# A change to a kernel

A Trainium2 kernel in raw Bass. Each change is traced through the code before it is run; then its result is given, and at the end why.

## The inputs

From the reference program:

~~~python
D_MODEL = 1024
BATCH = 1
SEQ = 256
DEPTH = 2
N_MIXERS = 2
EPS = 1e-6
ML_H = 4
ML_DV = 2 * D_MODEL // ML_H
ML_DQK = ML_DV // 2
ML_QK = ML_H * ML_DQK
ML_V = ML_H * ML_DV
ML_PROJ = 2 * ML_QK + 2 * ML_V + 2 * ML_H
ML_CHUNK = 64
CONV_K = 4
DA_DH = 64
DA_DV = 2 * DA_DH
DA_H = D_MODEL // DA_DV
DA_QK = DA_H * 2 * DA_DH
DA_PROJ = 2 * DA_QK + DA_H * DA_DV
DA_EPS = 1e-5
Q_BLOCK = 128
N_GROUPS = 4
EXPERTS_PER_GROUP = 8
N_EXPERTS = N_GROUPS * EXPERTS_PER_GROUP
TOP_K_IN_GROUP = 2
D_EXPERT = D_MODEL // 4
TOK_BLOCK = 128
kernel_name = 'hybrid_mlstm_diffattn_hmoe'
_drawn_inputs = setup_inputs
def setup_inputs(seed: int = 0) -> dict:
    key = jax.random.key(seed)
    ks = jax.random.split(key, 32)
    n_a = (DEPTH + 1) // 2
    n_b = DEPTH // 2
    D = D_MODEL
    def nrm(k, shape, scale):
        return jax.random.normal(k, shape, jnp.float32) * scale
    return {
        'x': nrm(ks[0], (BATCH, SEQ, D), 1.0),
        'norm_mix': 1.0 + nrm(ks[1], (DEPTH, D), 0.01),
        'norm_ffn': 1.0 + nrm(ks[2], (DEPTH, D), 0.01),
        'ml_w_in': nrm(ks[3], (n_a, D, ML_PROJ), D ** -0.5),
        'ml_conv': nrm(ks[4], (n_a, CONV_K, 2 * ML_QK), 0.5),
        'ml_b_i': nrm(ks[5], (n_a, ML_H), 0.1),
        'ml_b_f': jnp.linspace(3.0, 6.0, ML_H)[None, :] + nrm(ks[6], (n_a, ML_H), 0.01),
        'ml_norm': 1.0 + nrm(ks[7], (n_a, ML_V), 0.01),
        'ml_w_out': nrm(ks[8], (n_a, ML_V, D), ML_V ** -0.5),
        'da_w_in': nrm(ks[9], (n_b, D, DA_PROJ), D ** -0.5),
        'da_lq1': nrm(ks[10], (n_b, DA_DH), 0.1),
        'da_lk1': nrm(ks[11], (n_b, DA_DH), 0.1),
        'da_lq2': nrm(ks[12], (n_b, DA_DH), 0.1),
        'da_lk2': nrm(ks[13], (n_b, DA_DH), 0.1),
        'da_norm': 1.0 + nrm(ks[14], (n_b, DA_DV), 0.01),
        'da_w_out': nrm(ks[15], (n_b, DA_H * DA_DV, D), (DA_H * DA_DV) ** -0.5),
        'moe_w_group': nrm(ks[16], (DEPTH, D, N_GROUPS), D ** -0.5),
        'moe_b_group': nrm(ks[17], (DEPTH, N_GROUPS), 0.01),
        'moe_w_expert': nrm(ks[18], (DEPTH, D, N_EXPERTS), D ** -0.5),
        'moe_b_expert': nrm(ks[19], (DEPTH, N_EXPERTS), 0.01),
        'moe_w_gu': nrm(ks[20], (DEPTH, N_EXPERTS, D, 2 * D_EXPERT), D ** -0.5),
        'moe_w_down': nrm(ks[21], (DEPTH, N_EXPERTS, D_EXPERT, D), D_EXPERT ** -0.5),
        'final_norm': 1.0 + nrm(ks[22], (D,), 0.01),
    }
def setup_inputs(seed=0):
    import zlib
    import numpy as np
    out = dict(_drawn_inputs(seed))
    spreads = {}
    factors = {'ml_b_i': 64.0,
     'ml_norm': 12.755,
     'da_lq1': 6.59,
     'da_norm': 31.059,
     'moe_b_group': 26.403,
     'moe_b_expert': 10.792,
     'final_norm': 30.831,
     'norm_ffn': 6.371}
    for name, (base, spread) in spreads.items():
        noise = np.random.default_rng([zlib.crc32(name.encode()), seed]).standard_normal(out[name].shape)
        drawn = base * np.exp(spread * noise) if base else spread * noise
        out[name] = __import__('jax').numpy.asarray(drawn.astype(out[name].dtype))
    for name, factor in factors.items():
        out[name] = (out[name] * factor).astype(out[name].dtype)
    return out
~~~

## The kernel

This version passes the check below. Parts that the changes do not touch are left out, as marked.

~~~python
import math
from collections import deque
from contextlib import ExitStack
import concourse.bass as bass
from concourse import mybir
F32 = mybir.dt.float32
F32R = mybir.dt.float32r
BF16 = mybir.dt.bfloat16
I32 = mybir.dt.int32
U32 = mybir.dt.uint32
ALU = mybir.AluOpType
ACT = mybir.ActivationFunctionType
AX_X = mybir.AxisListType.X
P = 128
D = 1024
T = 256
NT = T // P
DC = D // P
EPS = 1e-6
HM = 4
# ... lines 21 to 26 left out
HA = 8
DH = 64
DVA = 128
# ... lines 30 to 41 left out
SPARE = 2
SPARE_COL = (5120, 7168)
# ... lines 44 to 50 stand in the diff
SCORES_AT = (3, 8, 12, 16, 18, 21, 24, 26)
TURN_AT = (8, 12, 16, 18, 21, 24, 26, 29)
VALUES_AT = (25, 27, 28, 30)
VALUE_BANK = (7, 7, 7, 7, 7, 0, 1, 2)
# ... lines 55 to 57 left out
XS = NPOS + W_TOP
UE = 3
U_ML_IN = 24
U_ML_OUT = 8
U_MOE = UE * 44
# ... lines 63 to 66 left out
U0_DA_IN = U0_MOE0 + U_MOE
# ... lines 68 to 70 left out
SPLIT0 = {"ml_in": 0, "ml_out": U_ML_IN}
# ... lines 72 to 78 left out
PART_W = 32
COL_RUNS = ((0, 0, N_RANK), (32, 0, N_WIDE), (64, 0, 1))
N_RANKED = sum(hi - lo for _, lo, hi in COL_RUNS)
C_RANKED = N_KEPT
# ... lines 83 to 86 left out
    at = C_RANKED
# ... lines 88 to 94 left out
        self.slot, self.col, self.first = slot, col, first
# ... lines 96 to 107 left out
SLOT_COL = []
PARTS = []
# ... lines 110 to 127 left out
N_PART = len(PARTS)
# ... lines 129 to 153 left out
C_DAN = C_MLN + VC
N_COLS = C_DAN + 1
def program(nc, x, norm_mix, norm_ffn, ml_w_in, ml_conv, ml_b_i, ml_b_f, ml_norm, ml_w_out,
# ... lines 157 to 159 left out
    with ExitStack() as ctx:
        def sb(name, shape, dt=F32):
            return ctx.enter_context(nc.sbuf_tensor(name, shape, dt))
        def sem(name):
            return ctx.enter_context(nc.semaphore(name))
        ring = sb("ring", [P, RING, UNIT])
        xres = sb("xres", [P, NT, D])
        xTh = sb("xTh", [P, DC, T], F32R)
# ... lines 168 to 174 stand in the diff
        vA = big[:, 4096:6144].rearrange("p (i v) -> p i v", i=NT)
        Xs = big[:, 0:DC * XS].rearrange("p (c s) -> p c s", c=DC)
        xrT = big[:, 0:2048].rearrange("p (c t) -> p c t", c=DC)
        sq_out = big[:, 2048:3072]
        xn = big[:, 6144:8192].rearrange("p (i d) -> p i d", i=NT)
# ... lines 180 to 182 left out
        wk = sb("wk", [P, 2304])
# ... lines 184 to 214 left out
        ident = sb("ident", [P, P])
# ... lines 216 to 222 left out
        earlier = sb("earlier", [E, E])
        expert_col = sb("expert_col", [E, 1])
        warm_in = sb("warm_in", [P, 1])
        warm_out = sb("warm_out", [P, 1])
        par_rows = sb("par_rows", [N_COLS, P])
        par = sb("par", [P, N_COLS])
# ... lines 229 to 236 stand in the diff
        hit = wh[:, 2:4, :]
        hit_1 = wl[:, 2:4, :]
        yh = wh[:, 0, :]
        yl = wl[:, 0, :]
        gT = wk[0:2 * HM, 2048:2048 + T]
# ... lines 242 to 246 left out
        st = sb("st", [P, 64])
# ... lines 248 to 257 left out
        ps = ctx.enter_context(nc.psum_tensor("ps", [P, 8, 512], F32))
# ... lines 259 to 261 left out
        chunk_used = sem("chunk_used")
# ... lines 263 to 274 left out
        put_mm = sem("put_mm")
# ... lines 276 to 292 left out
        xh_ready = sem("xh_ready")
        xl_ready = sem("xl_ready")
        gates_sel = sem("gates_sel")
        gates_copied = sem("gates_copied")
# ... lines 297 to 300 left out
        hit_ready = sem("hit_ready")
        gath_mm = sem("gath_mm")
# ... lines 303 to 308 stand in the diff
        act_warm = sem("act_warm")
        warm_ready = sem("warm_ready")
# ... lines 311 to 317 left out
        par_loaded = sem("par_loaded")
        consts_loaded = sem("consts_loaded")
        tables_made = sem("tables_made")
        pool_step = sem("pool_step")
        par_T = sem("par_T")
        par_ready = sem("par_ready")
        act_step = sem("act_step")
        dve_step = sem("dve_step")
# ... lines 326 to 332 stand in the diff
        gate_exp = sem("gate_exp")
        gate_pre = sem("gate_pre")
# ... lines 335 to 340 left out
        qk_ready = sem("qk_ready")
        vo_read = sem("vo_read")
# ... lines 343 to 355 left out
        res_done = sem("res_done")
# ... lines 357 to 372 left out
        g_fin_loaded = sem("g_fin_loaded")
        out_ready = sem("out_ready")
        out_stored = sem("out_stored")
# ... lines 376 to 379 left out
        def unit(u):
            p = PLACE[u]
            if p < RING:
                return ring[:, p, :]
            return big[:, SPARE_COL[p - RING]:SPARE_COL[p - RING] + UNIT]
        def loaded(u):
            return unit_loaded[PLACE[u]]
        def unit_is_there(eng, u):
            eng.wait_ge(loaded(u), 16 * NTH[u])
# ... lines 389 to 413 left out
        def _(sp):
# ... lines 415 to 458 left out
            for layer in range(2):
                sp.dma_start(w_rout[:, layer, :, E:], moe_w_group[layer].rearrange("(p c) g -> p c g", c=DC)).then_inc(consts_loaded, 16)
                sp.dma_start(w_rout[:, layer, :, 0:E], moe_w_expert[layer].rearrange("(p c) g -> p c g", c=DC)).then_inc(consts_loaded, 16)
                for i in range(NT):
                    sp.dma_start(b_rout[:, layer, i, E:], moe_b_group[layer:layer + 1, :].to_broadcast([P, G])).then_inc(consts_loaded, 16)
                    sp.dma_start(b_rout[:, layer, i, 0:E], moe_b_expert[layer:layer + 1, :].to_broadcast([P, E])).then_inc(consts_loaded, 16)
            for n, src in enumerate((da_lq1, da_lk1, da_lq2, da_lk2)):
                sp.dma_start(lam_in[:, n, :], src.to_broadcast([P, DH])).then_inc(consts_loaded, 16)
# ... lines 467 to 473 left out
            slot, k = UNITS_IN_ORDER[last - U0_MOE1]
# ... lines 475 to 483 stand in the diff
            pool.dma_start(par_rows[C_MLN:C_DAN, :], ml_norm[0].rearrange("(c p) -> c p", p=P)).then_inc(par_loaded, 16)
            pool.dma_start(par_rows[C_DAN:N_COLS, :], da_norm).then_inc(par_loaded, 16)
            nc.gpsimd.memset(warm_in[:], 1.0).then_inc(warm_ready, 1)
            steps = [0]
            def done(ins):
                steps[0] += 1
                ins.then_inc(pool_step, 1)
                pool.wait_ge(pool_step, steps[0])
# ... lines 492 to 532 left out
            at = 0
# ... lines 534 to 543 left out
            for layer in range(2):
# ... lines 545 to 548 left out
                pool.wait_ge(squares, NT * (2 * layer + 2))
# ... lines 550 to 552 left out
        def _(act):
            warmed = [0]
            def warm(func):
                if warmed[0]:
# ... lines 557 to 578 stand in the diff
                nc.scalar.copy(wh[:, c % BUFS, :], src).then_inc(h_made, 1)
            def first_h(u0, ch0, n=BUFS):
                unit_is_there(act, u0)
                for c in range(n):
                    make_h(ch0 + c, c, unit(u0)[:, c * CH:(c + 1) * CH])
            def output(u0, ch0, chunks, T0, n, g_cols):
                def pair(b):
                    act.wait_ge(y_T, T0 // 2 + b + 1)
                    for c in (2 * b, 2 * b + 1):
                        nc.scalar.mul(xTh[:, c % DC, :], ps[:, 4 + b % 4, c % 2 * T:(c % 2 + 1) * T], g_cols(c)).then_inc(yh_ready, 1)
                for b in range(4):
                    pair(b)
                for c in range(BUFS, 2 * chunks):
                    if c % 4 == 0:
                        unit_is_there(act, u0 + c // 4)
# ... lines 594 to 601 stand in the diff
                    make_h(ch0 + 8 * nb + c, c, unit(u)[:, c % 4 * CH:(c % 4 + 1) * CH])
                    if nb and c in AFTER:
# ... lines 604 to 613 stand in the diff
                    act.wait_ge(chunk_used, 8 * (nb + 1))
                    if c >= 2:
                        act.wait_ge(qk_ready, c - 1)
                    w = par[:, C_CONV + (TAPS - 1) * QC + c:C_CONV + (TAPS - 1) * QC + c + 1]
                    nc.scalar.mul(conv_u[:, c % 2, :], ps[:, c % 8, 0:T], w).then_inc(conv_tap, 1)
                if 0 < c <= QC:
                    act.wait_ge(conv_done, c)
                    nc.scalar.activation(qkT[:, c - 1, :], conv_u[:, (c - 1) % 2, :], ACT.Silu).then_inc(qk_ready, 1)
                if nb >= 4 and k % 2 == 0:
                    b, i = (nb - 4) % 4, k // 2
                    act.wait_ge(chunk_used, 8 * (nb + 1))
                    src = ps[:, (2 * b + i) % 8, :]
                    if nb < 8:
# ... lines 627 to 635 stand in the diff
                if nb == 6:
                    act.wait_ge(gate_pre, 1)
                    nc.scalar.activation(gr[:, 2, :], gr[:, 1, :], ACT.Exp, scale=-1.0).then_inc(act_step, 1)
                    act.wait_ge(act_step, 1)
                    nc.scalar.activation(gr[:, 3, :], gr[:, 2, :], ACT.Ln, bias=1.0).then_inc(gate_exp, 1)
                if nb == 8:
                    act.wait_ge(gate_rows, 1)
                    nc.scalar.activation(gr[:, 7, :], gr[:, 6, :], ACT.Exp, scale=-1.0).then_inc(gate_emt, 1)
# ... lines 644 to 653 left out
            for h in range(HM):
                for i in range(NT):
# ... lines 656 to 659 left out
                    nc.scalar.activation(iota, ps[:, 4 + 2 * (h % 2) + i, :], ACT.Square, scale=st[:, 48 + k:49 + k],
                                         accum_out=st[:, 40 + k:41 + k]).then_inc(hsq, 1)
# ... lines 662 to 702 left out
            def moe(layer):
# ... lines 704 to 716 left out
                for i in range(NT):
                    nc.scalar.activation(rt[:, 0, i, 0:G], lg[:, i, E:LOGITS], ACT.Exp, bias=st[:, 18 + i:19 + i],
                                         accum_out=st[:, 20 + i:21 + i]).then_inc(gsum, 1)
# ... lines 720 to 723 left out
                first_two = [act.value_load(first_at[0:1, part.col:part.col + 1], min_val=0, max_val=XS - PART_W) for part in PARTS[0:2]]
                for c in range(0, DC, 2):
                    act.wait_ge(gath_mm, DC * layer + c + 1)
# ... lines 727 to 738 stand in the diff
                if h >= 2:
                    act.wait_ge(aw_T, h - 1)
                for i in range(NT):
                    seg = slice(i * P, (2 * i + 1) * P)
                    for c in range(2):
                        k = 4 * b + 2 * i + c
                        nc.scalar.activation(ew[:, b, c, seg], ps[:, 2 * (1 - b) + c, seg], ACT.Exp,
                                             bias=st[:, 16 + k:17 + k], scale=DH ** -0.5,
                                             accum_out=st[:, 24 + k:25 + k]).then_inc(aex, 1)
            def keep_turned(h):
                act.wait_ge(aw_T, h + 1)
                nc.scalar.copy(awT[h], ps[:, 6, 0:384]).then_inc(awT_ready, 1)
            def head_squares(h):
# ... lines 752 to 754 left out
                for i in range(NT):
                    sq = nc.scalar.activation(conv_u[:, i, 0:DVA], og[:, i, h * DVA:(h + 1) * DVA], ACT.Square,
                                              accum_out=st[:, 40 + HA * i + h:41 + HA * i + h])
# ... lines 758 to 770 stand in the diff
                u = U0_DA_IN + 2 * nb + c // 4
                if c % 4 == 0:
# ... lines 773 to 781 stand in the diff
                if at in TURN_AT:
                    keep_turned(TURN_AT.index(at))
                if at in SCORES_AT:
# ... lines 785 to 796 left out
                head_squares(h)
# ... lines 798 to 804 stand in the diff
            def done(ins):
# ... lines 806 to 830 stand in the diff
                nc.vector.tensor_tensor(wl[:, b, :], src, wh[:, b, :].bitcast(F32), ALU.subtract).then_inc(l_made, 1)
            def first_l(u0, ch0, n=BUFS):
                for c in range(n):
                    make_l(ch0 + c, c, unit(u0)[:, c * CH:(c + 1) * CH])
            def output(u0, ch0, chunks, T0, n, g_cols):
                def pair(b):
                    dve.wait_ge(yh_ready, T0 + 2 * b + 2)
                    for c in (2 * b, 2 * b + 1):
                        nc.vector.scalar_tensor_tensor(out=xTl[:, c % DC, :], in0=ps[:, 4 + b % 4, c % 2 * T:(c % 2 + 1) * T],
                                                       scalar=g_cols(c), in1=xTh[:, c % DC, :].bitcast(F32),
                                                       op0=ALU.mult, op1=ALU.subtract).then_inc(yl_ready, 1)
                for b in range(4):
                    pair(b)
                for c in range(BUFS, 2 * chunks):
                    make_l(ch0 + c, c, unit(u0 + c // 4)[:, c % 4 * CH:(c % 4 + 1) * CH])
# ... lines 846 to 853 stand in the diff
            def split_small(h, l, w):
                done(nc.vector.tensor_copy(h, w))
                nc.vector.tensor_tensor(l, w, h.bitcast(F32), ALU.subtract).then_inc(small_split, 1)
            def add_out(i, half):
                sl = xres[:, i, half * 512:(half + 1) * 512]
                nc.vector.tensor_tensor(sl, sl, ps[:, 2 * i + half, :], ALU.add).then_inc(res_done, 1)
            def low_rows(layer, i):
                dve.wait_ge(xnh_ready, NT * layer + i + 1)
                nc.vector.scalar_tensor_tensor(out=xnl[:, i, :], in0=xres[:, i, :], scalar=st[:, 6 + i:7 + i], in1=xnh[:, i, :].bitcast(F32),
                                               op0=ALU.mult, op1=ALU.subtract).then_inc(xnl_ready, 1)
            def router_input(layer, chunks_done):
# ... lines 865 to 882 left out
                dve.wait_ge(chunk_used, chunks_done)
# ... lines 884 to 888 left out
            def residual(n, signal, count):
                for i in range(NT):
                    for half in range(2):
                        dve.wait_ge(signal, count)
                        sl = xres[:, i, half * 512:(half + 1) * 512]
# ... lines 894 to 910 stand in the diff
                c = 4 * nb + k
                u = conv_u[:, c % 2, :]
                src = ps[:, c % 8, 0:T]
                dve.wait_ge(conv_tap, c + 1)
                for tap in range(TAPS - 2, -1, -1):
                    lag = TAPS - 1 - tap
                    w = par[:, C_CONV + tap * QC + c:C_CONV + tap * QC + c + 1]
                    ins = nc.vector.scalar_tensor_tensor(out=u[:, lag:T], in0=src[:, 0:T - lag], scalar=w,
                                                         in1=u[:, lag:T], op0=ALU.mult, op1=ALU.add)
                    if lag < TAPS - 1:
# ... lines 921 to 928 stand in the diff
                        scaled = nc.vector.tensor_tensor(w_rout[:, layer, :, :], w_rout[:, layer, :, :],
                                                         g_ffn[:, layer, :].rearrange("p (c o) -> p c o", o=1).to_broadcast([P, DC, LOGITS]), ALU.mult)
                    scaled.then_inc(small_split, 1)
                    for n in range(2):
                        nc.vector.tensor_tensor_reduce(out=lam_x[:, n, :], in0=lam_in[:, 2 * n, :], in1=lam_in[:, 2 * n + 1, :],
                                                       scale=1.0, scalar=0.0, op0=ALU.mult, op1=ALU.add,
                                                       accum_out=lam_s[:, n:n + 1]).then_inc(lam_p, 1)
# ... lines 936 to 1084 left out
            def moe(layer):
# ... lines 1086 to 1169 left out
                nc.vector.tensor_tensor(st[:, 24:26], st[:, 16:18], st[:, 30:32], ALU.subtract).then_inc(gates_known, 1)
# ... lines 1171 to 1178 left out
                nc.vector.tensor_reduce(per(UNITS), keys_t[:, 0:8], AX_X, ALU.add).then_inc(units_known, 1)
                dve.wait_ge(pads_zero, 3 * (layer + 1))
# ... lines 1181 to 1189 stand in the diff
                for i in range(NT):
                    red = nc.vector.tensor_reduce(st[:, 8 + k + 2 * i:10 + k + 2 * i], ps[:, 2 - k // 2:4 - k // 2, i * P:(2 * i + 1) * P], AX_X, ALU.max)
# ... lines 1192 to 1204 left out
            def head_out_att(h):
                dve.wait_ge(apv, h + 1)
                for i in range(NT):
                    mul = nc.vector.tensor_scalar(og[:, i, h * DVA:(h + 1) * DVA], ps[:, VALUE_BANK[h], i * P:(i + 1) * P],
                                                  att_r[:, h, 2 * i:2 * i + 1], None, ALU.mult)
                mul.then_inc(apv_read, 1)
            def half_squares(half):
                own = st[:, 40:56].rearrange("p (i h) -> p i h", i=NT)[:, :, half * HA // 2:(half + 1) * HA // 2]
                dve.wait_ge(att_sq, HA // 2 * (half + 1))
                nc.vector.tensor_scalar(own, own, 1.0 / DVA, DA_EPS, ALU.mult, ALU.add).then_inc(hms, 1)
            def half_out(half):
                own = st[:, 40:56].rearrange("p (i h) -> p i h", i=NT)[:, :, half * HA // 2:(half + 1) * HA // 2]
                dve.wait_ge(hroot, 3 + half)
                done(nc.vector.reciprocal(own, own))
                for i in range(NT):
                    o = og[:, i, half * HA // 2 * DVA:(half + 1) * HA // 2 * DVA].rearrange("p (h v) -> p h v", h=HA // 2)
# ... lines 1221 to 1231 stand in the diff
                    if h >= 6:
                        head_out_att(h - 6)
                    combine(h)
            head_out_att(2)
            head_out_att(3)
# ... lines 1237 to 1243 stand in the diff
            half_out(0)
            head_out_att(6)
            head_out_att(7)
            half_squares(1)
# ... lines 1248 to 1277 stand in the diff
                return wh[:, ch % BUFS, cols], wl[:, ch % BUFS, cols]
            def project_T(ch0, nb, n):
                for c in range(DC):
                    if nb == 0:
# ... lines 1282 to 1291 stand in the diff
                    pe.wait_ge(l_made, ch + 1)
                    for i in range(NT):
                        mm = split_mm(ps[:, bank + i, :], x_tile(c, i), w_chunk(ch), c == 0, c == DC - 1)
                    mm.then_inc(chunk_used, 1)
            def output(layer, ch0, chunks, T0, to_T, before):
# ... lines 1297 to 1306 left out
                for c in range(chunks - 2):
                    pe.wait_ge(yl_ready, T0 + c + 1)
                    for half in range(2):
                        ch = ch0 + 2 * c + half
# ... lines 1311 to 1316 left out
                for i in range(NT):
                    for half in range(2):
                        for c in (chunks - 2, chunks - 1):
                            ch = ch0 + 2 * c + half
                            if i == 0:
                                pe.wait_ge(yl_ready, T0 + c + 1)
                                pe.wait_ge(l_made, ch + 1)
                            mm = split_mm(ps[:, 2 * i + half, :], x_tile(c % DC, i), w_chunk(ch), False, c == chunks - 1)
                            if i:
                                mm.then_inc(chunk_used, 1)
# ... lines 1327 to 1330 left out
            def turn_residual(layer, i):
                pe.wait_ge(res_done, 8 * layer + 2 * (i + 1))
                for c in range(DC):
                    mm = pe.transpose(ps[:, 4 + 2 * i + c // 4, c % 4 * P:(c % 4 + 1) * P], xres[:, i, c:D:DC], ident[:])
# ... lines 1335 to 1345 stand in the diff
                pe.wait_ge(gate_emt, 1)
                for i in range(NT):
# ... lines 1348 to 1353 left out
                pe.wait_ge(qk_ready, QC)
            def scores(h):
                if h >= 2:
                    pe.wait_ge(s_ready, h - 1)
                for s in range(2):
                    for c in range(2):
                        q, k = qkT[:, 2 * h + c, s * P:T], qkT[:, QC // 2 + 2 * h + c, s * P:(s + 1) * P]
                        mm = pe.matmul(ps[:, 2 + h % 2, s * T:s * T + T - s * P], k, q, start=(c == 0), stop=(c == 1))
                mm.then_inc(sc_mm, 1)
# ... lines 1363 to 1368 stand in the diff
                    project_T(0, nb, 0)
# ... lines 1370 to 1375 left out
                else:
                    pe.wait_ge(vo_read, 2 * (nb - 7))
# ... lines 1378 to 1499 left out
            def moe(layer):
# ... lines 1501 to 1534 left out
                pe.matmul(ps[:, 1, 64:64 + N_RANKED], per_expert[:, LEFT:LEFT + 1].to_broadcast([E, P]), pick[:, 0:N_RANKED], start=True, stop=True)
                pe.matmul(ps[0:1, 1, 128:128 + N_RANKED], expert_col[:], pick[:, 0:N_RANKED], start=True, stop=True).then_inc(cols_mm, 1)
                pe.wait_ge(xs_act, 4 * layer + 4)
# ... lines 1538 to 1544 stand in the diff
                    pe.wait_ge(aex, 4 * (h - 1))
                for i in range(NT):
                    for c in range(2):
                        bank = ps[:, 2 - 2 * (h % 2) + c, :]
# ... lines 1549 to 1570 left out
            def project_half_banks(nb, c):
                ch = 4 * SPLIT0["da_in"] + 8 * nb + c
                if nb == 0:
                    pe.wait_ge(xl_ready, DC + c + 1)
                pe.wait_ge(l_made, ch + 1)
                for cc in range(4):
                    dst = ps[:, QK_BANK[nb] + cc // 2, cc % 2 * T:(cc % 2 + 1) * T]
                    lhs = w_chunk(ch, slice(cc * P, (cc + 1) * P))
                    pe.matmul(dst, lhs[0], xTh[:, c, :], start=(c == 0 and cc % 2 == 0), stop=False, skip_group_check=True)
                    pe.matmul(dst, lhs[1], xTh[:, c, :], start=False, stop=False, skip_group_check=True)
# ... lines 1581 to 1586 stand in the diff
                nb, c = 2 + g // 8, g % 8
                ch = 4 * SPLIT0["da_in"] + 8 * nb + c
# ... lines 1589 to 1594 left out
                if g in (8, 16):
                    pe.wait_ge(qk_ready, QC + 8 + g // 2)
# ... lines 1597 to 1631 left out
~~~

## The check

Each version is built for the chip and then run in the instruction-level simulator with its race detector on. The run must end, and the outputs must be finite and agree with the reference within bounds. A version can fail by a data race, a semaphore race, a deadlock, NaN or inf, wrong values, a read of memory that it has not written, or a refusal by the build. The simulator fills memory that was never written with NaN and refuses most reads of bytes that still belong to an earlier tile.

## Change 1, to the kernel above

~~~diff
--- before.py
+++ after.py
@@ -44,7 +44,6 @@
 SPARE_AT = ((6, 10), (10, 11))
 CH = 512
 BUFS = 4
-ML_FIRST = 2
 AFTER = (2, 4, 6, 7)
 DA_BLOCKS = (0, 2, 1, 3, 4, 5)
 QK_BANK = (0, 2, 4, 4)
@@ -168,7 +167,9 @@
         xTl = sb("xTl", [P, DC, T], F32R)
         wh = sb("wh", [P, BUFS, CH], F32R)
         wl = sb("wl", [P, BUFS, CH], F32R)
+        big_at = -(-nc.sbuf_base // 32) * 32
         big = sb("big", [P, 12 * 1024])
+        wg = nc.alloc_sbuf_tensor_at("wg", [P, 2, DC, P], F32R, offset=big_at + 8192 * 4)
         qkT = big[:, 0:QC * T].rearrange("p (c t) -> p c t", c=QC)
         v_sb = big[:, 4096:8192].rearrange("p (i v) -> p i v", i=NT)
         og = big[:, 8192:12288].rearrange("p (i v) -> p i v", i=NT)
@@ -229,8 +230,10 @@
         g_mix = sb("g_mix", [P, 2, DC])
         g_ffn = sb("g_ffn", [P, 2, DC])
         w_gate = sb("w_gate", [P, DC, 2 * HM])
-        wg_h = wh[:, 2:4, :].rearrange("p b (k m) -> p (b k) m", m=P)
-        wg_l = wl[:, 2:4, :].rearrange("p b (k m) -> p (b k) m", m=P)
+        wg_h, wg_l = wg[:, 0, :, :], wg[:, 1, :, :]
+        rms_diag = wk[:, 1536:1792].rearrange("p (i t) -> p i t", i=NT)
+        rms_row = wk[:, 1792:2048]
+        x_fit = wk[:, 512:1536].rearrange("p (b t) -> p b t", b=4)
         xnh = xTh[:, :, :].rearrange("p c t -> p (c t)").rearrange("p (i d) -> p i d", i=NT)
         xnl = xTl[:, :, :].rearrange("p c t -> p (c t)").rearrange("p (i d) -> p i d", i=NT)
         g_fin = big[:, SPARE_COL[0]:SPARE_COL[0] + D]
@@ -303,6 +306,11 @@
         xs_act = sem("xs_act")
         xs_dve = sem("xs_dve")
         x_loaded = sem("x_loaded")
+        rms_diag_made = sem("rms_diag_made")
+        rms_row_mm = sem("rms_row_mm")
+        rms_row_made = sem("rms_row_made")
+        rms_mix = sem("rms_mix")
+        x_scaled = sem("x_scaled")
         g_mix_loaded = sem("g_mix_loaded")
         w_gate_loaded = sem("w_gate_loaded")
         conv_tap = sem("conv_tap")
@@ -326,7 +334,6 @@
         squares = sem("squares")
         ms_ready = sem("ms_ready")
         root_ready = sem("root_ready")
-        xn_ready = sem("xn_ready")
         xn_T = sem("xn_T")
         gates_mm = sem("gates_mm")
         gates_read = sem("gates_read")
@@ -475,9 +482,11 @@
             sp.wait_ge(gu_mm if k < 2 else y_mm, N_PART + LAST_PART[slot] + 1)
             sp.dma_start(g_fin, final_norm.rearrange("(o d) -> o d", o=1).to_broadcast([P, D])).then_inc(g_fin_loaded, 16)
             for i in range(NT):
-                sp.wait_ge(out_ready, i + 1)
-                sp.dma_start(out[0, i * P:(i + 1) * P, :], xn[:, i, :]).then_inc(out_stored, 16)
-            sp.wait_ge(out_stored, 16 * NT)
+                for half in range(2):
+                    sp.wait_ge(out_ready, 2 * i + half + 1)
+                    cols = slice(half * 512, (half + 1) * 512)
+                    sp.dma_start(out[0, i * P:(i + 1) * P, cols], xn[:, i, cols]).then_inc(out_stored, 16)
+            sp.wait_ge(out_stored, 16 * 2 * NT)
         @block.gpsimd
         def _(pool):
             pool.dma_start(par_rows[C_CONV:C_MLN, :], ml_conv[0].rearrange("j (c p) -> (j c) p", p=P)).then_inc(par_loaded, 16)
@@ -557,22 +566,26 @@
                     act.wait_ge(act_warm, warmed[0])
                 nc.scalar.activation(warm_out[:], warm_in[:], func).then_inc(act_warm, 1)
                 warmed[0] += 1
-            def norm(n):
+            def square(n, i):
                 if n:
-                    warm(ACT.Sqrt)
-                for i in range(NT):
-                    if n == 0:
-                        act.wait_ge(x_loaded, 16 * NT)
-                    else:
-                        act.wait_ge(res_done, 4 * (n - 1) + 2 * (i + 1))
-                    nc.scalar.activation(xn[:, i, :], xres[:, i, :], ACT.Square,
-                                         accum_out=st[:, i:i + 1]).then_inc(squares, 1)
-                    act.wait_ge(ms_ready, NT * n + i + 1)
+                    act.wait_ge(res_done, 4 * (n - 1) + 2 * (i + 1))
+                nc.scalar.activation(xn[:, i, :], xres[:, i, :], ACT.Square,
+                                     accum_out=st[:, i:i + 1]).then_inc(squares, 1)
+            def both_roots(n):
+                act.wait_ge(ms_ready, NT * (n + 1))
+                nc.scalar.activation(st[:, 4:6], st[:, 2:4], ACT.Sqrt).then_inc(root_ready, NT)
+            def last_norm():
+                warm(ACT.Sqrt)
+                for i in range(NT):
+                    square(4, i)
+                    act.wait_ge(ms_ready, NT * 4 + i + 1)
                     nc.scalar.activation(st[:, 4 + i:5 + i], st[:, 2 + i:3 + i], ACT.Sqrt).then_inc(root_ready, 1)
-            def evac_T(n, g_col):
-                for c in range(DC):
-                    act.wait_ge(xn_T, 2 * n + c // 2 + 1)
-                    nc.scalar.mul(xTh[:, c, :], ps[:, 4 + c // 2, c % 2 * T:(c % 2 + 1) * T], g_col[:, c:c + 1]).then_inc(xh_ready, 1)
+            def scaled_h(c):
+                act.wait_ge(x_scaled, c + 1)
+                nc.scalar.copy(xTh[:, c, :], x_fit[:, c % 4, :]).then_inc(xh_ready, 1)
+            def raw_h(c):
+                act.wait_ge(xn_T, DC // 2 + c // 2 + 1)
+                nc.scalar.mul(xTh[:, c, :], ps[:, 4 + c // 2, c % 2 * T:(c % 2 + 1) * T], g_mix[:, 1, c:c + 1]).then_inc(xh_ready, 1)
             def make_h(ch, c, src):
                 if ch >= BUFS:
                     act.wait_ge(chunk_used, ch - (BUFS - 1))
@@ -594,8 +607,8 @@
                     make_h(ch0 + c, c, unit(u0 + c // 4)[:, c % 4 * CH:(c % 4 + 1) * CH])
                     if c % 4 == 3 and c // 4 + 3 < chunks // 2:
                         pair(c // 4 + 3)
-            def split_block(u0, ch0, nb, after, there=BUFS):
-                for c in range(there if nb == 0 else 0, DC):
+            def split_block(u0, ch0, nb, after):
+                for c in range(BUFS if nb == 0 else 0, DC):
                     u = u0 + 2 * nb + c // 4
                     if c % 4 == 0:
                         unit_is_there(act, u)
@@ -604,10 +617,16 @@
                         after(nb - 1, AFTER.index(c))
             act.wait_ge(warm_ready, 1)
             warm(ACT.Sqrt)
-            norm(0)
-            first_h(0, 0, ML_FIRST)
-            act.wait_ge(g_mix_loaded, 16)
-            evac_T(0, g_mix[:, 0, :])
+            act.wait_ge(x_loaded, 16 * NT)
+            square(0, 0)
+            both_roots(0)
+            for c in range(DC):
+                scaled_h(c)
+                if c == 1:
+                    unit_is_there(act, 0)
+                if c in (1, 3):
+                    for k in (c - 1, c):
+                        make_h(k, k, unit(0)[:, k * CH:(k + 1) * CH])
             def ml_after(nb, k):
                 c = 4 * nb + k
                 if nb < 4:
@@ -627,9 +646,8 @@
                         nc.scalar.copy(v_sb[:, i, b * DV:(b + 1) * DV], src).then_inc(vo_read, 1)
                     else:
                         nc.scalar.activation(og[:, i, b * DV:(b + 1) * DV], src, ACT.Sigmoid).then_inc(vo_read, 1)
-            act.wait_ge(gates_mm, 1)
             for nb in range(12):
-                split_block(0, 0, nb, ml_after, ML_FIRST)
+                split_block(0, 0, nb, ml_after)
                 if nb == 4:
                     act.wait_ge(lam_p, 2)
                     nc.scalar.activation(lam_s[:, 2:4], lam_s[:, 0:2], ACT.Exp).then_inc(lam_e, 1)
@@ -727,12 +745,14 @@
                     nc.scalar.mul(Xs[:, c, 0:NPOS], ps[:, c, :], g_ffn[:, layer, c:c + 1]).then_inc(xs_act, 1)
                 experts(layer, first_two)
             moe(0)
-            norm(2)
+            warm(ACT.Sqrt)
+            act.wait_ge(put_mm, N_PART)
             first_h(U0_DA_IN, 4 * SPLIT0["da_in"])
-            evac_T(2, g_mix[:, 1, :])
-            def da_after(nb, k):
-                act.wait_ge(chunk_used, 4 * SPLIT0["da_in"] + 8 * (nb + 1))
-                nc.scalar.copy(qkT[:, 4 * DA_BLOCKS[nb] + k, :], ps[:, QK_BANK[nb] + k // 2, k % 2 * T:(k % 2 + 1) * T]).then_inc(qk_ready, 1)
+            square(2, 0)
+            for c in range(DC):
+                raw_h(c)
+            square(2, 1)
+            both_roots(2)
             def exps(h):
                 b = h % 2
                 act.wait_ge(asc_max, h + 1)
@@ -758,13 +778,14 @@
                 sq.then_inc(att_sq, 1)
             def values_kept(b, i):
                 act.wait_ge(chunk_used, 4 * SPLIT0["da_in"] + 8 * (b + 5))
-                nc.scalar.copy(vA[:, i, b * 512:(b + 1) * 512], ps[:, 4 + i, :]).then_inc(vo_read, 1)
+                act.wait_ge(rms_mix, NT)
+                nc.scalar.mul(vA[:, i, b * 512:(b + 1) * 512], ps[:, 4 + i, :], st[:, 6 + i:7 + i]).then_inc(vo_read, 1)
             def half_root(half):
                 act.wait_ge(hms, 3 + half)
                 own = st[:, 40:56].rearrange("p (i h) -> p i h", i=NT)[:, :, half * HA // 2:(half + 1) * HA // 2]
                 nc.scalar.activation(own, own, ACT.Sqrt).then_inc(hroot, 1)
             for nb in range(2):
-                split_block(U0_DA_IN, 4 * SPLIT0["da_in"], nb, da_after)
+                split_block(U0_DA_IN, 4 * SPLIT0["da_in"], nb, lambda nb, k: None)
             warm(ACT.Exp)
             for g in range(32):
                 nb, c = 2 + g // 8, g % 8
@@ -773,9 +794,6 @@
                     unit_is_there(act, u)
                 make_h(4 * SPLIT0["da_in"] + 8 * nb + c, c, unit(u)[:, c % 4 * CH:(c % 4 + 1) * CH])
                 at = g - AHEAD
-                if at in (0, 8, 16):
-                    for k in range(4):
-                        da_after(1 + at // 8, k)
                 if at == 24:
                     for i in range(NT):
                         values_kept(0, i)
@@ -798,7 +816,7 @@
             half_root(1)
             output(U0_DA_OUT, 4 * SPLIT0["da_out"], HA, VC, 2, lambda c: lam_s[:, 6:7])
             moe(1)
-            norm(4)
+            last_norm()
         @block.vector
         def _(dve):
             steps = [0]
@@ -806,25 +824,43 @@
                 steps[0] += 1
                 ins.then_inc(dve_step, 1)
                 dve.wait_ge(dve_step, steps[0])
-            def norm(n):
-                for i in range(NT):
-                    dve.wait_ge(squares, NT * n + i + 1)
+            def both_squares(n):
+                dve.wait_ge(squares, NT * (n + 1))
+                nc.vector.tensor_scalar(st[:, 2:4], st[:, 0:2], 1.0 / D, EPS, ALU.mult, ALU.add).then_inc(ms_ready, NT)
+            def both_rms(n):
+                dve.wait_ge(root_ready, NT * (n + 1))
+                nc.vector.reciprocal(st[:, 6:8], st[:, 4:6]).then_inc(rms_mix, 1)
+                dve.wait_ge(rms_mix, n // 2 + 1)
+                for i in range(NT):
+                    nc.vector.tensor_scalar(rms_diag[:, i, :], ident[:], st[:, 6 + i:7 + i], None, ALU.mult).then_inc(rms_diag_made, 1)
+            def make_rms_row(n, bank):
+                dve.wait_ge(rms_row_mm, n // 2 + 1)
+                nc.vector.tensor_copy(rms_row, ps[:, bank, 0:T]).then_inc(rms_row_made, 1)
+                dve.wait_ge(rms_row_made, n // 2 + 1)
+            def last_norm():
+                for i in range(NT):
+                    dve.wait_ge(squares, NT * 4 + i + 1)
                     nc.vector.tensor_scalar(st[:, 2 + i:3 + i], st[:, i:i + 1], 1.0 / D, EPS, ALU.mult, ALU.add).then_inc(ms_ready, 1)
-                    dve.wait_ge(root_ready, NT * n + i + 1)
+                    dve.wait_ge(root_ready, NT * 4 + i + 1)
                     done(nc.vector.reciprocal(st[:, 6 + i:7 + i], st[:, 4 + i:5 + i]))
-                    if n < 4:
-                        nc.vector.tensor_scalar(xn[:, i, :], xres[:, i, :], st[:, 6 + i:7 + i], None, ALU.mult).then_inc(xn_ready, 1)
-                    else:
-                        dve.wait_ge(g_fin_loaded, 16)
-                        nc.vector.scalar_tensor_tensor(out=xn[:, i, :], in0=xres[:, i, :], scalar=st[:, 6 + i:7 + i],
-                                                       in1=g_fin, op0=ALU.mult, op1=ALU.mult).then_inc(out_ready, 1)
-            def evac_T(n, g_col):
-                for c in range(DC):
-                    if c % 2 == 0:
-                        dve.wait_ge(xh_ready, DC * (n // 2) + c + 2)
-                    nc.vector.scalar_tensor_tensor(out=xTl[:, c, :], in0=ps[:, 4 + c // 2, c % 2 * T:(c % 2 + 1) * T],
-                                                   scalar=g_col[:, c:c + 1], in1=xTh[:, c, :].bitcast(F32),
-                                                   op0=ALU.mult, op1=ALU.subtract).then_inc(xl_ready, 1)
+                    dve.wait_ge(g_fin_loaded, 16)
+                    for half in range(2):
+                        cols = slice(half * 512, (half + 1) * 512)
+                        nc.vector.scalar_tensor_tensor(out=xn[:, i, cols], in0=xres[:, i, cols], scalar=st[:, 6 + i:7 + i],
+                                                       in1=g_fin[:, cols], op0=ALU.mult, op1=ALU.mult).then_inc(out_ready, 1)
+            def scaled(c):
+                if c >= 4:
+                    dve.wait_ge(xl_ready, c - 3)
+                nc.vector.scalar_tensor_tensor(out=x_fit[:, c % 4, :], in0=ps[:, 4 + c // 2, c % 2 * T:(c % 2 + 1) * T], scalar=g_mix[:, 0, c:c + 1],
+                                               in1=rms_row, op0=ALU.mult, op1=ALU.mult).then_inc(x_scaled, 1)
+            def scaled_l(c):
+                dve.wait_ge(xh_ready, c + 1)
+                nc.vector.tensor_tensor(xTl[:, c, :], x_fit[:, c % 4, :], xTh[:, c, :].bitcast(F32), ALU.subtract).then_inc(xl_ready, 1)
+            def raw_l(c):
+                dve.wait_ge(xh_ready, DC + c + 1)
+                nc.vector.scalar_tensor_tensor(out=xTl[:, c, :], in0=ps[:, 4 + c // 2, c % 2 * T:(c % 2 + 1) * T],
+                                               scalar=g_mix[:, 1, c:c + 1], in1=xTh[:, c, :].bitcast(F32),
+                                               op0=ALU.mult, op1=ALU.subtract).then_inc(xl_ready, 1)
             def make_l(ch, c, src):
                 dve.wait_ge(h_made, ch + 1)
                 b = c % BUFS
@@ -846,8 +882,8 @@
                     if c % 4 == 3 and c // 4 + 3 < chunks // 2:
                         pair(c // 4 + 3)
                 router_input(n // 2, ch0 + 2 * chunks)
-            def split_block(u0, ch0, nb, after, there=BUFS):
-                for c in range(there if nb == 0 else 0, DC):
+            def split_block(u0, ch0, nb, after):
+                for c in range(BUFS if nb == 0 else 0, DC):
                     make_l(ch0 + 8 * nb + c, c, unit(u0 + 2 * nb + c // 4)[:, c % 4 * CH:(c % 4 + 1) * CH])
                     if nb and c in AFTER:
                         after(nb - 1, AFTER.index(c))
@@ -894,17 +930,34 @@
                         sl = sl.rearrange("p (q d) -> p q d", q=2)
                         add = ps[:, 2 * half:2 * half + 2, i * 256:(i + 1) * 256]
                         nc.vector.tensor_tensor(sl, sl, add, ALU.add).then_inc(res_done, 1)
-            norm(0)
+            dve.wait_ge(x_loaded, 16 * NT)
+            nc.vector.tensor_tensor_reduce(out=xn[:, 1, :], in0=xres[:, 1, :], in1=xres[:, 1, :], scale=1.0, scalar=0.0,
+                                           op0=ALU.mult, op1=ALU.add, accum_out=st[:, 1:2]).then_inc(squares, 1)
+            both_squares(0)
             dve.wait_ge(w_gate_loaded, 16)
             dve.wait_ge(wg_zero, 2)
             split_small(wg_h[:, :, 0:2 * HM], wg_l[:, :, 0:2 * HM], w_gate[:])
+            dve.wait_ge(pool_step, 2)
+            both_rms(0)
+            make_rms_row(0, 0)
             dve.wait_ge(g_mix_loaded, 16)
-            evac_T(0, g_mix[:, 0, :])
-            dve.wait_ge(par_T, 1)
-            nc.vector.tensor_copy(par[:], ps[:, 0, 0:N_COLS]).then_inc(par_ready, 1)
-            first_l(0, 0, ML_FIRST)
-            dve.wait_ge(gates_mm, 1)
-            nc.vector.tensor_copy(gT, ps[0:2 * HM, 7, 0:T]).then_inc(gates_copied, 1)
+            for b in range(DC // 2):
+                if b == 0:
+                    dve.wait_ge(xn_T, 1)
+                    scaled(0)
+                    scaled(1)
+                scaled_l(2 * b)
+                scaled_l(2 * b + 1)
+                if b == 0:
+                    dve.wait_ge(par_T, 1)
+                    nc.vector.tensor_copy(par[:], ps[:, 1, 0:N_COLS]).then_inc(par_ready, 1)
+                if b + 1 < DC // 2:
+                    dve.wait_ge(xn_T, b + 2)
+                    scaled(2 * b + 2)
+                    scaled(2 * b + 3)
+                if b < 2:
+                    for c in (2 * b, 2 * b + 1):
+                        make_l(c, c, unit(0)[:, c * CH:(c + 1) * CH])
             def ml_after(nb, k):
                 if nb >= 4:
                     return
@@ -921,8 +974,11 @@
                         done(ins)
                     else:
                         ins.then_inc(conv_done, 1)
+                if c == 0:
+                    dve.wait_ge(gates_mm, 1)
+                    nc.vector.tensor_copy(gT, ps[0:2 * HM, 0, T:2 * T]).then_inc(gates_copied, 1)
             for nb in range(12):
-                split_block(0, 0, nb, ml_after, ML_FIRST)
+                split_block(0, 0, nb, ml_after)
                 if nb == 3:
                     dve.wait_ge(consts_loaded, CONSTS)
                     for layer in range(2):
@@ -1181,9 +1237,18 @@
                 experts(layer)
                 residual(2 * layer + 1, put_mm, N_PART * (layer + 1))
             moe(0)
-            norm(2)
-            first_l(U0_DA_IN, 4 * SPLIT0["da_in"])
-            evac_T(2, g_mix[:, 1, :])
+            for b in range(DC // 2):
+                if b < 2:
+                    for c in (2 * b, 2 * b + 1):
+                        make_l(4 * SPLIT0["da_in"] + c, c, unit(U0_DA_IN)[:, c * CH:(c + 1) * CH])
+                raw_l(2 * b)
+                raw_l(2 * b + 1)
+            both_squares(2)
+            both_rms(2)
+            def da_after(nb, k):
+                dve.wait_ge(chunk_used, 4 * SPLIT0["da_in"] + 8 * (nb + 1))
+                nc.vector.tensor_tensor(qkT[:, 4 * DA_BLOCKS[nb] + k, :], ps[:, QK_BANK[nb] + k // 2, k % 2 * T:(k % 2 + 1) * T],
+                                        rms_row, ALU.mult).then_inc(qk_ready, 1)
             def maxima(h):
                 k = 4 * (h % 2)
                 dve.wait_ge(asc_mm, h + 1)
@@ -1221,11 +1286,16 @@
                     r = st[:, 40 + HA * i + half * HA // 2:40 + HA * i + (half + 1) * HA // 2].rearrange("p (h o) -> p h o", o=1)
                     nc.vector.tensor_tensor(o, o, r.to_broadcast([P, HA // 2, DVA]), ALU.mult).then_inc(y_ready, 1)
             for nb in range(2):
-                split_block(U0_DA_IN, 4 * SPLIT0["da_in"], nb, lambda nb, k: None)
+                if nb:
+                    make_rms_row(2, 7)
+                split_block(U0_DA_IN, 4 * SPLIT0["da_in"], nb, da_after)
             for g in range(32):
                 nb, c = 2 + g // 8, g % 8
                 make_l(4 * SPLIT0["da_in"] + 8 * nb + c, c, unit(U0_DA_IN + 2 * nb + c // 4)[:, c % 4 * CH:(c % 4 + 1) * CH])
                 at = g - AHEAD
+                if at in (0, 8, 16):
+                    for k in range(4):
+                        da_after(1 + at // 8, k)
                 if at in SCORES_AT:
                     h = SCORES_AT.index(at)
                     maxima(h)
@@ -1237,7 +1307,7 @@
             half_squares(0)
             first_l(U0_DA_OUT, 4 * SPLIT0["da_out"], 3)
             dve.wait_ge(chunk_used, 4 * SPLIT0["da_in"] + 8 * 6)
-            nc.vector.tensor_copy(vA[:, 1, 512:1024], ps[:, 5, :]).then_inc(vo_read, 1)
+            nc.vector.tensor_scalar(vA[:, 1, 512:1024], ps[:, 5, :], st[:, 7:8], None, ALU.mult).then_inc(vo_read, 1)
             make_l(4 * SPLIT0["da_out"] + 3, 3, unit(U0_DA_OUT)[:, 3 * CH:4 * CH])
             head_out_att(4)
             head_out_att(5)
@@ -1248,30 +1318,23 @@
             half_out(1)
             output(U0_DA_OUT, 4 * SPLIT0["da_out"], HA, VC, 2, lambda c: lam_s[:, 6:7])
             moe(1)
-            norm(4)
+            last_norm()
         @block.tensor
         def _(pe):
             def split_mm(dst, lhs, rhs, start, stop):
                 pe.matmul(dst, lhs[0], rhs[0], start=start, stop=False)
                 pe.matmul(dst, lhs[1], rhs[0], start=False, stop=False)
                 return pe.matmul(dst, lhs[0], rhs[1], start=False, stop=stop)
-            def input_T(n):
-                if n:
-                    pe.wait_ge(res_done, 4 * n)
-                for i in range(NT):
-                    pe.wait_ge(xn_ready, NT * (n // 2) + i + 1)
-                    for c in range(DC):
-                        col = (c % 2) * T + i * P
-                        mm = pe.transpose(ps[:, 4 + c // 2, col:col + P], xn[:, i, c:D:DC], ident[:])
-                        if i == NT - 1 and c % 2:
-                            mm.then_inc(xn_T, 1)
-                if n == 0:
-                    pe.wait_ge(tables_made, 1)
-                    pe.wait_ge(par_loaded, 48)
-                    pe.transpose(ps[:, 0, 0:N_COLS], par_rows[:], ident[0:N_COLS, 0:N_COLS]).then_inc(par_T, 1)
-                    pe.wait_ge(par_ready, 1)
-                if n == 0:
-                    pe.wait_ge(xl_ready, DC)
+            def turn_input(c, i):
+                col = (c % 2) * T + i * P
+                mm = pe.transpose(ps[:, 4 + c // 2, col:col + P], xres[:, i, c:D:DC], ident[:])
+                if i == NT - 1 and c % 2:
+                    mm.then_inc(xn_T, 1)
+            def spread_rms(n, bank):
+                for i in range(NT):
+                    pe.wait_ge(rms_diag_made, NT * (n // 2) + i + 1)
+                    mm = pe.matmul(ps[:, bank, i * P:(i + 1) * P], warm_in[:].to_broadcast([P, P]), rms_diag[:, i, :], start=True, stop=True)
+                mm.then_inc(rms_row_mm, 1)
             def x_tile(c, i):
                 return xTh[:, c, i * P:(i + 1) * P], xTl[:, c, i * P:(i + 1) * P]
             def w_chunk(ch, cols=slice(0, CH)):
@@ -1282,10 +1345,16 @@
                         pe.wait_ge(xl_ready, DC * (n // 2) + c + 1)
                     ch = ch0 + 8 * nb + c
                     pe.wait_ge(l_made, ch + 1)
+                    x_c = xTh[:, c, :], xTl[:, c, :]
                     for cc in range(4):
-                        mm = split_mm(ps[:, (nb % 2) * 4 + cc, 0:T], w_chunk(ch, slice(cc * P, (cc + 1) * P)),
-                                      (xTh[:, c, :], xTl[:, c, :]), c == 0, c == DC - 1)
+                        mm = split_mm(ps[:, (nb % 2) * 4 + cc, 0:T], w_chunk(ch, slice(cc * P, (cc + 1) * P)), x_c, c == 0, c == DC - 1)
+                        if nb == 0 and cc == 0:
+                            pe.matmul(ps[:, 0, T:2 * T], wg_h[:, c, :], x_c[0], start=False, stop=False, skip_group_check=True)
+                            pe.matmul(ps[:, 0, T:2 * T], wg_l[:, c, :], x_c[0], start=False, stop=False, skip_group_check=True)
+                            gates = pe.matmul(ps[:, 0, T:2 * T], wg_h[:, c, :], x_c[1], start=False, stop=(c == DC - 1), skip_group_check=True)
                     mm.then_inc(chunk_used, 1)
+                if nb == 0:
+                    gates.then_inc(gates_mm, 1)
             def project(ch0, nb, bank):
                 for c in range(DC):
                     ch = ch0 + 8 * nb + c
@@ -1335,11 +1404,17 @@
                     if c % 4 == 3:
                         mm.then_inc(res_T, 1)
             pe.wait_ge(pool_step, 2)
-            input_T(0)
+            pe.wait_ge(x_loaded, 16 * NT)
+            for c in range(DC):
+                for i in range(NT):
+                    turn_input(c, i)
+                if c == 4:
+                    pe.wait_ge(warm_ready, 1)
+                    spread_rms(0, 0)
+            pe.wait_ge(par_loaded, 48)
+            pe.transpose(ps[:, 1, 0:N_COLS], par_rows[:], ident[0:N_COLS, 0:N_COLS]).then_inc(par_T, 1)
+            pe.wait_ge(par_ready, 1)
             pe.wait_ge(small_split, 1)
-            for c in range(DC):
-                mm = split_mm(ps[:, 7, 0:T], (wg_h[:, c, :], wg_l[:, c, :]), (xTh[:, c, :], xTl[:, c, :]), c == 0, c == DC - 1)
-            mm.then_inc(gates_mm, 1)
             def gate_parts():
                 pe.wait_ge(vo_read, 12)
                 pe.wait_ge(gate_rows, 1)
@@ -1363,6 +1438,8 @@
             for nb in range(12):
                 if nb < 4:
                     if nb == 1:
+                        pe.wait_ge(tables_made, 1)
+                    if nb == 2:
                         pe.wait_ge(gates_copied, 1)
                     if nb >= 2:
                         pe.wait_ge(conv_done, 4 * (nb - 1))
@@ -1538,7 +1615,10 @@
                 pe.wait_ge(xs_dve, 4 * layer + 4)
                 experts(layer)
             moe(0)
-            input_T(2)
+            for i in range(NT):
+                pe.wait_ge(res_done, 4 + 2 * (i + 1))
+                for c in range(DC):
+                    turn_input(c, i)
             def a_scores(h):
                 pe.wait_ge(qk_ready, QC + 8 + 8 * (h // 4))
                 if h >= 2:
@@ -1581,6 +1661,8 @@
                     mm = pe.matmul(dst, lhs[0], xTl[:, c, :], start=False, stop=(c == DC - 1), skip_group_check=True)
                 mm.then_inc(chunk_used, 1)
             for nb in range(2):
+                if nb:
+                    spread_rms(2, 7)
                 for c in range(DC):
                     project_half_banks(nb, c)
             for g in range(32):
~~~

### Trace

1. The hunks in order.
- `ML_FIRST` is dropped.
- `wg` is a new F32R tensor placed at `big_at + 8192 * 4`, over `big` columns 8192 to 10239. `wg_h` and `wg_l` move there from `wh`/`wl`.
- `wk` gets views `x_fit` 512:1536, `rms_diag` 1536:1792 and `rms_row` 1792:2048.
- Five semaphores are added and `xn_ready` goes.
- SP stores the output in four half tiles.
- ACT: `norm`/`evac_T` become `square`, `both_roots`, `scaled_h`, `raw_h` and `last_norm`. `da_after` leaves ACT, and `values_kept` scales by `st[:, 6 + i]`.
- DVE: the matching `both_squares`, `both_rms`, `make_rms_row`, `scaled`, `scaled_l` and `raw_l`. `da_after` moves here, `par` is read from bank 1, and `gT` from bank 0, T:2T.
- PE: `turn_input` transposes `xres` into banks 4 to 7, `spread_rms` uses bank 0 then 7, and the gates join block 0 in bank 0. The `tables_made` wait moves to nb 1 and `gates_copied` to nb 2.

2. `wg` is 2·8·128·4 = 8192 bytes, so it ends at column 10240 inside `big`. `xn` ends at 8192, so the two square outputs miss it. `og` starts at 8192, but ACT writes it from nb 8 after `chunk_used` reaches 72, long past the gate matmuls of block 0. The second spare starts at 7168 and also overlaps. Its loads are in left-out lines, and the old `norm(0)` already wrote the same spare through `xn`. The zero fill is left out; DVE waits `wg_zero` 2 before `split_small`, and PE waits `small_split` 1. The allocator call itself cannot be judged from the printed lines.

3. First norm. ACT's `square(0, 0)` and DVE's `tensor_tensor_reduce` each add 1 to `squares`, so `both_squares(0)` waits for 2. `ms_ready` and `root_ready` gain 2 at once, matching the old totals of 2 per norm; the later waits of 3, 4 and so on stay aligned. The Trainium skill (overview) speaks of compute semaphores incrementing by 1, so an increment of 2 is a small build risk. The language describes it as "Can increment by 1" and states no refusal.

4. `spread_rms(0, 0)` multiplies ones by a diagonal, giving r_t on every partition. `warm_in` is ready through `warm_ready`, and `ident` through `pool_step` 2 on both DVE and PE. The second matmul's start clears bits, not data, so columns 0 to 127 survive. DVE copies after `rms_row_mm` 1. PE reaches bank 0 again only after `xl_ready`, which follows `rms_row`.

5. The `x_fit` loop. b=0: `scaled(0)`, `scaled(1)`, then `scaled_l(0)` waits `xh_ready` 1. ACT's c=1 then makes weight chunks 0 and 1. For c=4, `scaled` waits `xl_ready` 1; that follows ACT's read of slot 0 through `xh_ready` 1 and is DVE's own read. For c=7 it waits 4. ACT reads `x_fit` in SBUF here, not PSUM, so one-chunk waits give no bank sharing. `par_T` uses bank 1, and PE waits `par_ready` before block 0 writes it. No waiting cycle: PE reaches `par_T` without needing any `scaled` result.

6. Gates. At c=0, cc=0 the split matmul starts bank 0 and clears the whole bank's bits. The first gate matmul with start False then overwrites T:2T and the later ones accumulate. No later start hits bank 0 until nb 2, which waits `gates_copied` 1. DVE copies `gT` at ml index 0 during its nb 1, after the convolution of bank 0, whose ACT read has finished through `conv_tap` 1. ACT has moved to bank 1. This closes.

7. Second norm, buffers. ACT waits `put_mm` N_PART before `first_h` overwrites `wh`; DVE passed the same wait in `residual`. PE turns tile 0 at `res_done` 6 while DVE still reads banks 0 to 3; the writes go to banks 4 to 7. `xn_T` counts 5 to 8 for pairs 0 to 3, as `raw_h` asks.

8. Second norm, evacuation. `raw_h(c)` waits `xn_T` and reads `ps[:, 4 + c // 2, ...]`, then adds to `xh_ready`. `raw_l(c)` has `dve.wait_ge(xh_ready, DC + c + 1)` and reads the same `ps[:, 4 + c // 2, ...]`. Are ACT and DVE ever in one bank together? For c=0: after `raw_h(0)`, `xh_ready` is 9, which releases `raw_l(0)` on bank 4, columns 0 to 255. ACT's next instruction is `raw_h(1)`, on bank 4, columns 256 to 511. Its `xn_T` 5 is already met, and it waits for nothing from DVE. DVE's earlier `make_l` of chunks 0 and 1 needs only ACT's `first_h`, issued before, so DVE can be standing at the wait.

9. Nothing orders `raw_l(0)` against `raw_h(1)`. The removed `evac_T` had `if c % 2 == 0: dve.wait_ge(xh_ready, DC * (n // 2) + c + 2)`, which held DVE until both halves of the bank were read by ACT. The third pair repeats it: `raw_l(4)` at `xh_ready` 13 against `raw_h(5)`, both bank 6. The last pair is `raw_l(6)` against `raw_h(7)`, bank 7. The Trainium skill (PSUM) says two engines on one bank and quadrant collide even at disjoint columns, reads against reads included. All four quadrants are touched by both. The surviving `output` keeps the whole-bank wait, `yh_ready, T0 + 2 * b + 2`.

10. DA block. PE's `spread_rms(2, 7)` follows nb 0, whose `xl_ready` waits cover the reads of bank 7. `rms_diag_made` 3 and 4 come from `both_rms(2)`, which needs `root_ready` 6 from ACT before its split blocks. DVE's `make_rms_row(2, 7)` waits `rms_row_mm` 2 after making every nb 0 chunk, so there is no cycle. `qk_ready` now grows from DVE by 4 at nb 1, then at 0, 8 and 16, the same totals. q and k are scaled per token by `rms_row`, v by `st[:, 6:8]`, which maxima at 8 and above do not touch. `values_kept` waits `rms_mix` 2, the total of two increments. The arithmetic is right. Uses of `wk` 1536:2048 in left-out lines cannot be checked.

11. Output. `out_ready` rises 1 to 4, waited as 2i + half + 1; `out_stored` ends at 64. DVE overwrites `xn` after `squares` for that tile. This closes.

12. Weighing. The data flow, counts and values hold on the printed lines. The one fault met is step 9: ACT and DVE read one PSUM bank with no order between them, in four pairs of the second norm. It is a bank conflict, likely on the natural schedule because each even `raw_l` is released just as ACT begins the other half. The remaining doubts are whether the detector charges two reads of a bank, then the increment of 2 and the placed tensor at build. The forecast is a reported race on a PSUM bank.

Verdict before the run: it fails with a data race (chance of passing: 36 in 100).

### Result

The version failed with a data race.

~~~text
PsumBankConflict: PSUM bank conflict (core 0): DVE READ(ps) and the earlier Activation READ(ps) both use PSUM bank 4, partitions 0-31, and nothing orders them: the earlier instruction is Activation instruction #445 and engine DVE is only synchronized with Activation instructions through #444.
Prior Instruction I-6350 : ACT Activation wait:S[xn_T]>=5 out=[dt.float32r@xTh_set+256:[[2048, 128], [1, 256]]] in=[dt.float32@ps_set+2304:[[4096, 128], [1, 256]], 0, dt.float32@g_mix_set+9:[[16, 128], [1, 1]], 0] func=ActivationFunctionType.Identity  update:S[xh_ready]++1
Current Instruction I-9939 : DVE TensorScalarPtr wait:S[xh_ready]>=9 out=[dt.float32r@xTl_set:[[2048, 128], [1, 256]]] in=[dt.float32@ps_set+2048:[[4096, 128], [1, 256]], dt.float32@g_mix_set+8:[[16, 128], [1, 1]], dt.float32@xTh_set:[[2048, 128], [1, 256]]] op0=AluOpType.mult reverse0=False op1=AluOpType.subtract reverse1=False apply_transpose=False is_tensor_scalar_addr=False is_scalar_tensor_tensor=True is_tensor_tensor_scan=False negate_second_output=False  update:S[xl_ready]++1
~~~

## Trying a fix

Steps 8 and 9 already found this fault. Activation #445, waiting for `xn_T` 5, is `raw_h(1)` at `ps` offset 2304; DVE's I-9939, waiting for `xh_ready` 9, is `raw_l(0)` at offset 2048. Both use bank 4. A repair can make each even `raw_l` wait for both halves.

~~~diff
--- before.py
+++ after.py
@@ -858,5 +858,6 @@
                 nc.vector.tensor_tensor(xTl[:, c, :], x_fit[:, c % 4, :], xTh[:, c, :].bitcast(F32), ALU.subtract).then_inc(xl_ready, 1)
             def raw_l(c):
-                dve.wait_ge(xh_ready, DC + c + 1)
+                if c % 2 == 0:
+                    dve.wait_ge(xh_ready, DC + c + 2)
                 nc.vector.scalar_tensor_tensor(out=xTl[:, c, :], in0=ps[:, 4 + c // 2, c % 2 * T:(c % 2 + 1) * T],
                                                scalar=g_mix[:, 1, c:c + 1], in1=xTh[:, c, :].bitcast(F32),
~~~

`raw_l(0)`, `raw_l(2)`, `raw_l(4)` and `raw_l(6)` now wait for `xh_ready` 10, 12, 14 and 16, so ACT has left the bank before DVE reads either half. The odd chunks follow in DVE's program order under the same wait. ACT reaches 16 without waiting for `xl_ready`, so no cycle is added. The first norm reads `x_fit` from SBUF on ACT. Left-out uses of `wk` and the late life of `rms_row` remain the main risk of a hidden fault. Chance of passing: 72 in 100.

The patched version passed the check.

The pass confirms the cause: with the even-chunk waits in place, the check reports no conflict and no second fault. The patched version was not run on a chip. The patch cures the fault and adds no more order than the bank rule asks. It gives up only the overlap of an even `raw_l` with ACT's second read of the same bank. The risks named for `wk` and `rms_row` were guesses at left-out lines.

## Why change 1 failed

The rule is in the message and in the Trainium skill's PSUM page: two engines on one bank and quadrant collide, ScalarE read with VectorE read included, at disjoint columns too. Before the change, `evac_T` protected these reads by its wait at even c. If the accesses overlap on a chip, they raise `PSUM_COLLISION` and mostly return wrong data, so the outputs of a run on a chip could be wrong.

The trace in hindsight. The forecast was right. Steps 8 and 9 decided it and hold. The result settles step 12's doubt whether "the detector charges two reads of a bank": it does. It also settles the build doubts of steps 2 and 3: the increment of 2 and the tensor placed over `big` were both accepted, since the failing version reached the simulator and the patched version passed. The zero fill and spare loads in step 2, and the other uses of `wk` in step 10, rested on left-out lines.

To carry over. When a change rewrites code in which two engines use PSUM, check each wait per bank and quadrant, not per chunk: with two chunks in one bank, every access of one engine, reads included, must be ordered one way or the other against every access of the other engine to the same quadrant of that bank.
